# A change to a kernel

A Trainium2 kernel in raw Bass. Each change is traced through the code before it is run; then its result is given, and at the end why.

## The inputs

From the reference program:

~~~python
D_MODEL = 1024
BATCH = 1
SEQ = 512
DEPTH = 2
D_MIX = D_MODEL
D_A = D_MIX // 2
N_HEADS_A = 8
HEAD_DIM_A = D_A // N_HEADS_A
CHUNK = 128
D_B = D_MIX - D_A
N_GROUPS_B = 8
HYENA_ORDER = 2
N_PROJ_B = HYENA_ORDER + 1
SHORT_K = 3
IN_COLS = 2 * D_A + N_PROJ_B * D_B
FILTER_EMB = 33
FILTER_BANDS = (FILTER_EMB - 1) // 2
FILTER_WIDTH = 64
FILTER_OUT_SCALE = 0.1
DECAY_TARGET = 1e-2
FAST_DECAY_PCT = 0.3
SLOW_DECAY_PCT = 1.5
MAX_DECAY = math.log(DECAY_TARGET) / FAST_DECAY_PCT
MIN_DECAY = math.log(DECAY_TARGET) / SLOW_DECAY_PCT
D_FF = 2816
HALF_STEP = 0.5
RMS_EPS = 1e-6
LN_EPS = 1e-5
kernel_name = 'hybrid_gmlp_hyena_macaron_encoder'
_drawn_inputs = setup_inputs
def setup_inputs(seed: int = 0) -> dict:
    key = jax.random.key(seed)
    ks = iter(jax.random.split(key, 40))
    def nrm(shape, scale):
        return jax.random.normal(next(ks), shape, jnp.float32) * scale
    def gain(shape):
        return 1.0 + nrm(shape, 0.05)
    L = DEPTH
    return {
        'x': nrm((BATCH, SEQ, D_MODEL), 1.0),
        'ffn1_pre_g': gain((L, D_MODEL)),
        'ffn1_w_gate': nrm((L, D_MODEL, D_FF), D_MODEL ** -0.5),
        'ffn1_w_up': nrm((L, D_MODEL, D_FF), D_MODEL ** -0.5),
        'ffn1_w_down': nrm((L, D_FF, D_MODEL), D_FF ** -0.5),
        'ffn1_post_g': gain((L, D_MODEL)),
        'mix_pre_g': gain((L, D_MODEL)),
        'mix_w_in': nrm((L, D_MODEL, IN_COLS), D_MODEL ** -0.5),
        'gmlp_ln_g': gain((L, D_A)),
        'gmlp_ln_b': nrm((L, D_A), 0.02),
        'gmlp_w_s': nrm((L, N_HEADS_A, CHUNK, CHUNK), CHUNK ** -0.5),
        'gmlp_b_s': gain((L, N_HEADS_A, CHUNK)),
        'hy_conv_w': nrm((L, SHORT_K, N_PROJ_B * D_B), SHORT_K ** -0.5),
        'hy_conv_b': nrm((L, N_PROJ_B * D_B), 0.02),
        'hy_filt_w1': nrm((L, FILTER_EMB, FILTER_WIDTH), FILTER_EMB ** -0.5),
        'hy_filt_b1': nrm((L, FILTER_WIDTH), 0.1),
        'hy_filt_w2': nrm((L, FILTER_WIDTH, FILTER_WIDTH), FILTER_WIDTH ** -0.5),
        'hy_filt_b2': nrm((L, FILTER_WIDTH), 0.1),
        'hy_filt_w3': nrm((L, FILTER_WIDTH, FILTER_WIDTH), FILTER_WIDTH ** -0.5),
        'hy_filt_b3': nrm((L, FILTER_WIDTH), 0.1),
        'hy_filt_freq': gain((L, FILTER_WIDTH)),
        'hy_filt_w_out': nrm((L, FILTER_WIDTH, HYENA_ORDER * 2 * D_B), FILTER_OUT_SCALE * FILTER_WIDTH ** -0.5),
        'hy_skip': nrm((L, HYENA_ORDER, D_B), 0.5),
        'mix_w_out': nrm((L, D_MIX, D_MODEL), D_MIX ** -0.5),
        'mix_post_g': gain((L, D_MODEL)),
        'ffn2_pre_g': gain((L, D_MODEL)),
        'ffn2_w_gate': nrm((L, D_MODEL, D_FF), D_MODEL ** -0.5),
        'ffn2_w_up': nrm((L, D_MODEL, D_FF), D_MODEL ** -0.5),
        'ffn2_w_down': nrm((L, D_FF, D_MODEL), D_FF ** -0.5),
        'ffn2_post_g': gain((L, D_MODEL)),
    }
def setup_inputs(seed=0):
    import zlib
    import numpy as np
    out = dict(_drawn_inputs(seed))
    spreads = {}
    factors = {'gmlp_ln_b': 4.33}
    for name, (base, spread) in spreads.items():
        noise = np.random.default_rng([zlib.crc32(name.encode()), seed]).standard_normal(out[name].shape)
        drawn = base * np.exp(spread * noise) if base else spread * noise
        out[name] = __import__('jax').numpy.asarray(drawn.astype(out[name].dtype))
    for name, factor in factors.items():
        out[name] = (out[name] * factor).astype(out[name].dtype)
    return out
~~~

## The kernel

This version passes the check below. Parts that the changes do not touch are left out, as marked.

~~~python
from contextlib import ExitStack
import numpy as np
import concourse.bass as bass
from concourse import mybir
F32 = mybir.dt.float32
F32R = mybir.dt.float32r
I32 = mybir.dt.int32
ALU = mybir.AluOpType
ACT = mybir.ActivationFunctionType
P = 128
SEQ = 512
D_MODEL = 1024
D_FF = 2816
D_B = 512
HEADS = 8
HEAD_DIM = 64
DEPTH = 2
FILTER_EMB = 33
RMS_EPS = 1e-6
LN_EPS = 1e-5
KT = D_MODEL // P
FT = D_FF // P
NT = SEQ // P
HALF_SEQ = SEQ // 2
BLOCK = 1024
UP_BLOCKS = 2 * FT
DOWN_BLOCKS = FT // 2
FFN_BLOCKS = UP_BLOCKS + 2 * DOWN_BLOCKS
MIX_BLOCKS = 40
LAYER_BLOCKS = 2 * FFN_BLOCKS + MIX_BLOCKS
FFN_AT = (0, FFN_BLOCKS + MIX_BLOCKS)
MIX_AT = FFN_BLOCKS
RING = 4
AHEAD = 2
assert LAYER_BLOCKS % RING == 0 and UP_BLOCKS % RING == 0 and DOWN_BLOCKS == 11
PRE = (0, 16, 32)
CONV_W = 48
CONV_B = 84
FILT_B = 96
PARAMS = 100
PK_WS = 0
PK_LNG = 1024
PK_LNB = 1536
PK_BS = 2048
PK_W = 2560
PK_Z = 2944
PK_SKIP = 3456
PACK = 3968
ROUND = 1.5 * 2.0 ** 23
PI_BELOW = 3.1415925
TWO_PI = 6.283185307179586
MIX_STEPS = (
# ... lines 53 to 67 left out
BANK_SET = {"z": 0, "v": 4, "filter_sum0": 0, "u": 4, "filter_diff0": 0, "fold0": 0, "gmlp": 4,
# ... lines 69 to 72 left out
RESULTS = sum(s[3] for s in MIX_STEPS)
SIGNALLED = {"v": 3, "filter_sum": 4, "filter_diff": 4, "gmlp": 4, "inverse": 3}
STAGED = {"z": 1, "g1": 1, "g2": 1, "u": 1, "v": 4, "filter_sum": 4, "filter_diff": 4, "fold": 4,
          "kernel_cos": 2, "kernel_sin": 2, "forward_low": 4, "forward_high": 4, "inverse": 4}
VECTOR_LINKS = 173
def bank_set(kind, n):
    return BANK_SET[kind if kind in BANK_SET else f"{kind}{n}"]
def build_encoder(nc, blocks, xt, params, pack, filt_out, skip1, decay, squares, out):
    base = (nc.sbuf_base + 31) // 32 * 32
    place = [base]
    def sb(name, shape, dt=F32, at=None):
        size = 4 * int(np.prod(shape[1:]))
        if at is None:
# ... lines 86 to 89 left out
    h_hi = sb("h_hi", [P, KT, SEQ], F32R)
    h_lo = sb("h_lo", [P, KT, SEQ], F32R)
# ... lines 92 to 94 left out
    raw = sb("raw_blocks", [P, RING, BLOCK])
    w_hi = sb("block_hi", [P, RING, BLOCK], F32R)
    w_lo = sb("block_lo", [P, RING, BLOCK], F32R)
# ... lines 98 to 112 left out
    scale_b = sb("rms_scale", [P, SEQ])
    T = [sb(f"work{i}", [P, SEQ]) for i in range(4)]
    hid = sb("square_sum_or_filter_hidden", [P, SEQ])
    wo = sb("filter_out_weights", [P, D_B])
    ident = sb("identity", [P, P])
    ones = sb("ones", [P, P])
    par = sb("layer_params", [P, PARAMS])
# ... lines 120 to 126 left out
    with ExitStack() as ctx:
        bank = [ctx.enter_context(nc.psum_tensor(f"bank{i}", [P, SEQ], F32)) for i in range(8)]
        def sem(name):
            return ctx.enter_context(nc.semaphore(name))
        landed = [sem(f"block_landed{i}") for i in range(RING)]
        x_loaded = sem("x_loaded")
        tables_loaded = sem("tables_loaded")
        params_loaded = sem("params_loaded")
        pack_loaded = sem("pack_loaded")
# ... lines 136 to 139 left out
        block_hi = sem("block_hi_ready")
        block_split = sem("block_split")
        block_used = sem("block_used")
        x_ready = sem("x_updated")
        h_hi_ready = sem("h_hi_ready")
        h_ready = sem("h_split")
        square_ready = sem("square_ready")
        summed = sem("squares_summed")
        cols_ready = sem("mean_square_columns")
        diag_ready = sem("scale_diagonal")
        scale_ready = sem("scale_broadcast")
        par_ready = sem("params_scaled")
        bank_scaled = sem("gate_up_scaled")
        silu_ready = sem("silu_ready")
        hidden_ready = sem("hidden_ready")
# ... lines 155 to 157 left out
        chain = sem("vector_step")
# ... lines 159 to 180 left out
        def n_block(l, k):
            return l * LAYER_BLOCKS + k
        def n_landed(l, k):
            return (l * (LAYER_BLOCKS // RING) + (k // RING) + 1) * 16
        def n_tile(l, s, k):
            return l * 24 + (8 * s + k)
        def n_updated(l, s, k):
            return l * 24 + (8 * s + k + 1)
        def n_columns(l, s, post):
            return l * 6 + (2 * s + post + 1)
        def n_summed(l, s, post, k):
            return l * 42 + (7 * (2 * s + post) + k + 1)
        def n_square(l, s, post, k):
            return l * 48 + (16 * s + 8 * post + k)
        def n_norm(l, s, post):
            return l * 6 + (2 * s + post)
        def n_hidden(l, part, f):
            return l * (2 * FT) + (FT * part + f)
# ... lines 199 to 206 left out
        def n_read(l, e, i):
            return l * RESULTS + (base_of[e] + i)
        def n_staged(l, e, i):
            return l * staged_of[-1] + (staged_of[e] + i)
        def wait_block(eng, l, k):
            eng.wait_ge(block_used, n_block(l, k + 1) + RING)
# ... lines 213 to 220 left out
        def n_y_done(l, s, half, d):
            return l * 18 + (6 * s + 3 * half + d)
        def last_down(s, half):
            if s == 1:
                return MIX_AT + 35 + 4 * half
            return FFN_AT[s // 2] + UP_BLOCKS + (half + 1) * DOWN_BLOCKS - 1
# ... lines 227 to 234 left out
            return None
        @block.sync
        def _(sp):
            with sp.Fori(0, DEPTH * LAYER_BLOCKS // RING) as r:
                for j in range(RING):
                    sp.wait_ge(block_split, r * RING + (j + 1))
                    sp.dma_start(raw[:, j], blocks[r * RING + j]).then_inc(landed[j], 16)
            for k in range(KT):
                sp.wait_ge(x_ready, n_updated(DEPTH - 1, 2, k + 1))
                sp.dma_start(out[:, k], x[:, k]).then_inc(stored, 16)
            sp.wait_ge(stored, 16 * KT)
        @block.gpsimd
        def _(pool):
            pool.sem_inc(summed, 1)
            pool.dma_start(x[:, 0:4], xt[:, 0:4]).then_inc(x_loaded, 16)
            pool.dma_start(x[:, 4:8], xt[:, 4:8]).then_inc(x_loaded, 16)
            pool.dma_start(ident[:], squares[0]).then_inc(tables_loaded, 16)
            pool.dma_start(ones[:], squares[1]).then_inc(tables_loaded, 16)
            def sum_squares(l, s, post):
                pool.wait_ge(cols_ready, n_columns(l, s, post))
                for k in range(1, KT):
                    pool.wait_ge(square_ready, n_square(l, s, post, k + 1))
                    first = T[2][:] if k == 1 else hid[:]
                    if k > 1:
                        pool.wait_ge(summed, n_summed(l, s, post, k - 1))
                    nc.gpsimd.tensor_tensor(hid[:], first, T[2 + k % 2][:], ALU.add).then_inc(summed, 1)
            with pool.Fori(0, DEPTH) as l:
                pool.wait_ge(x_ready, n_updated(l, 0, 0))
                pool.sem_inc(load_go, 1)
                pool.dma_start(par[:], params[l]).then_inc(params_loaded, 16)
                sum_squares(l, 0, 0)
                sum_squares(l, 0, 1)
                wait_block(pool, l, last_down(0, 1))
                pool.sem_inc(load_go, 1)
                pool.dma_start(pk[:], pack[l]).then_inc(pack_loaded, 16)
                pool.dma_start(wo[:], filt_out[l * 2]).then_inc(filt_loaded, 16)
                sum_squares(l, 1, 0)
                pool.wait_ge(x_ready, n_updated(l, 0, 8))
                pool.sem_inc(load_go, 1)
                pool.dma_start(decay_sb[:], decay).then_inc(decay_loaded, 16)
                pool.wait_ge(pack_loaded, (l + 1) * 16)
                for t in range(NT):
                    pool.wait_ge(ln_centred, l * NT + (t + 1))
                    nc.gpsimd.tensor_tensor(v[:, t], v[:, t], pk[:, PK_LNG:PK_LNG + 512], ALU.mult)\
                        .then_inc(ln_chain, 1)
                    pool.wait_ge(ln_chain, l * NT + (t + 1))
                    nc.gpsimd.tensor_tensor(v[:, t], v[:, t], pk[:, PK_LNB:PK_LNB + 512], ALU.add)\
                        .then_inc(ln_ready, 1)
                e = MIX_STEPS.index(("filter_diff", 0, (), 4))
                wait_result(pool, l, e, 4)
                pool.sem_inc(load_go, 1)
                pool.dma_start(wo[:], filt_out[l * 2 + 1]).then_inc(filt_loaded, 16)
                e = MIX_STEPS.index(("g2", 3, (23,), 1))
                pool.wait_ge(result_read, n_read(l, e, 1))
                pool.sem_inc(load_go, 1)
                pool.dma_start(scale_b[0:1, :], skip1[l]).then_inc(skip_loaded, 16)
                sum_squares(l, 1, 1)
                sum_squares(l, 2, 0)
                sum_squares(l, 2, 1)
        @block.scalar
        def _(act):
            def split_hi(l, k, slot=None):
                slot = k % RING if slot is None else slot
                act.wait_ge(landed[slot], n_landed(l, k))
                act.wait_ge(block_used, n_block(l, k + 1))
                nc.scalar.activation(w_hi[:, slot], raw[:, slot], ACT.Copy).then_inc(block_hi, 1)
            def square_tile(l, s, post, k, src):
                act.wait_ge(summed, n_summed(l, s, post, max(k - 2, 1) if k >= 2 else 0))
                nc.scalar.activation(T[2 + k % 2][:], src, ACT.Square).then_inc(square_ready, 1)
            def before(l, s):
                for k in range(KT):
                    if s:
                        act.wait_ge(x_ready, n_updated(l, s - 1, k + 1))
                    nc.scalar.activation(h_hi[:, k], x[:, k], ACT.Copy,
                                         scale=par[:, PRE[s] + k:PRE[s] + k + 1]).then_inc(h_hi_ready, 1)
                    square_tile(l, s, 0, k, x[:, k])
            def after_half(l, s, half):
                for d in range(4):
                    k = 4 * half + d
                    if d < 3:
                        act.wait_ge(y_done, n_y_done(l, s, half, d + 1))
                    else:
                        wait_block(act, l, last_down(s, half))
                    if half == 0:
                        nc.scalar.activation(y[:, d], bank[4 + d][:], ACT.Copy)
                    square_tile(l, s, 1, k, bank[4 + d][:])
            def hidden(l, part, f):
                act.wait_ge(bank_scaled, n_hidden(l, part, f) * 2 + 1)
                nc.scalar.activation(T[1][:], T[0][:], ACT.Silu).then_inc(silu_ready, 1)
                act.wait_ge(hidden_ready, n_hidden(l, part, f) + 1)
                nc.scalar.activation(a_hi[:, f], T[3][:], ACT.Copy).then_inc(hidden_hi, 1)
            def ffn(l, part):
                k0 = FFN_AT[part]
                s = 2 * part
                for f in (0, 1):
                    split_hi(l, k0 + 2 * f + AHEAD)
                    split_hi(l, k0 + 2 * f + 1 + AHEAD)
                    hidden(l, part, f)
                with act.Fori(0, UP_BLOCKS // RING - 1) as i:
                    for f in (2, 3):
                        for b in (0, 1):
                            j = k0 + 2 * f + b + AHEAD
                            act.wait_ge(landed[j % RING],
                                        (l * (LAYER_BLOCKS // RING) + i + (j // RING + 1)) * 16)
                            act.wait_ge(block_used, l * LAYER_BLOCKS + i * RING + (j + 1))
                            nc.scalar.activation(w_hi[:, j % RING], raw[:, j % RING], ACT.Copy)\
                                .then_inc(block_hi, 1)
                        n = l * (2 * FT) + i * 2 + (FT * part + f)
                        act.wait_ge(bank_scaled, n * 2 + 1)
                        nc.scalar.activation(T[1][:], T[0][:], ACT.Silu).then_inc(silu_ready, 1)
                        act.wait_ge(hidden_ready, n + 1)
                        nc.scalar.activation(a_hi[:, i * 2 + f], T[3][:], ACT.Copy).then_inc(hidden_hi, 1)
                for half in (0, 1):
                    down(l, s, k0 + UP_BLOCKS + half * DOWN_BLOCKS, half)
            def down(l, s, k1, half):
                split_hi(l, k1 + AHEAD)
                with act.Fori(0, 2) as i:
                    for b in range(RING):
                        j = k1 + 1 + b + AHEAD
                        act.wait_ge(landed[j % RING],
                                    (l * (LAYER_BLOCKS // RING) + i + (j // RING + 1)) * 16)
                        act.wait_ge(block_used, l * LAYER_BLOCKS + i * RING + (j + 1))
                        nc.scalar.activation(w_hi[:, j % RING], raw[:, j % RING], ACT.Copy)\
                            .then_inc(block_hi, 1)
                for b in (9, 10):
                    if k1 + b + AHEAD < LAYER_BLOCKS:
                        split_hi(l, k1 + b + AHEAD)
                after_half(l, s, half)
            def mix_step(l, e):
                kind, n, blks, _ = MIX_STEPS[e]
# ... lines 365 to 422 left out
                elif kind == "cat_a":
                    for c in range(4):
                        act.wait_ge(gmlp_ready, l * 4 + (c + 1))
                        nc.scalar.activation(h_hi[:, c], u[:, c], ACT.Copy).then_inc(cat_hi, 1)
            def middle_tap(l, e, kind, n):
                c = n + {"z": 0, "g1": 4, "g2": 8}[kind]
                dst = {"z": zg2, "g1": g1, "g2": zg2}[kind]
                act.wait_ge(result_read, n_read(l, e, 1))
                nc.scalar.activation(dst[:, n], T[n % 2][:], ACT.Identity,
                                     bias=par[:, CONV_B + c:CONV_B + c + 1],
                                     scale=par[:, CONV_W + 12 + c:CONV_W + 13 + c]).then_inc(staged, 1)
            def cat_yb(l, c):
                act.wait_ge(gated, l * 4 + (c + 1))
                nc.scalar.activation(h_hi[:, 4 + c], T[c % 2][:], ACT.Copy).then_inc(cat_hi, 1)
            act.wait_ge(x_loaded, 32)
            with act.Fori(0, DEPTH) as l:
                act.wait_ge(params_loaded, (l + 1) * 16)
                act.wait_ge(x_ready, n_updated(l, 0, 0))
                split_hi(l, 0)
                split_hi(l, 1)
                before(l, 0)
                ffn(l, 0)
                before(l, 1)
                for e in range(len(MIX_STEPS)):
                    mix_step(l, e)
                for k in range(34, 40):
                    split_hi(l, MIX_AT + k + AHEAD)
                    if k == 35:
                        after_half(l, 1, 0)
                after_half(l, 1, 1)
                before(l, 2)
                ffn(l, 1)
        @block.vector
        def _(vec):
            links = [0]
            def link(l, ins):
                links[0] += 1
                ins.then_inc(chain, 1)
                vec.wait_ge(chain, l * VECTOR_LINKS + links[0])
            def split_lo(l, k, slot=None):
                slot = k % RING
                vec.wait_ge(block_hi, n_block(l, k + 1))
                nc.vector.tensor_tensor(w_lo[:, slot], raw[:, slot], w_hi[:, slot], ALU.subtract)\
                    .then_inc(block_split, 1)
            def h_low(l, s, k):
                vec.wait_ge(h_hi_ready, n_tile(l, s, k + 1))
                nc.vector.scalar_tensor_tensor(h_lo[:, k], x[:, k], par[:, PRE[s] + k:PRE[s] + k + 1],
                                               h_hi[:, k], ALU.mult, ALU.subtract).then_inc(h_ready, 1)
            def inverse_root(l, dst):
                guess = dst.bitcast(I32)
                link(l, nc.vector.tensor_scalar(guess, mean_sq[:].bitcast(I32), 1, None,
                                                ALU.logical_shift_right))
                link(l, nc.vector.tensor_scalar(guess, guess, -1, 0x5F3759DF, ALU.mult, ALU.add))
                for _ in range(3):
                    link(l, nc.vector.tensor_tensor(newton[:], dst, dst, ALU.mult))
                    link(l, nc.vector.scalar_tensor_tensor(newton[:], newton[:], -0.5, mean_sq[:],
                                                           ALU.mult, ALU.mult))
                    link(l, nc.vector.scalar_tensor_tensor(dst, newton[:], 1.5, dst, ALU.add, ALU.mult))
            def scale_columns(l, s, post):
                src = bank[2 if post else 4]
                vec.wait_ge(cols_ready, n_columns(l, s, post) + 1)
                link(l, nc.vector.tensor_scalar(mean_sq[:], src[:, 0:NT], 1.0 / D_MODEL, RMS_EPS,
                                                ALU.mult, ALU.add))
                inverse_root(l, rcol[:])
                nc.vector.tensor_tensor(
                    T[0][:].rearrange("p (t j) -> p t j", t=NT),
                    ident[:].unsqueeze(1).broadcast_to([P, NT, P]),
                    rcol[:].unsqueeze(2).broadcast_to([P, NT, P]), ALU.mult).then_inc(diag_ready, 1)
            def scale_tile(l, s, post):
                vec.wait_ge(scale_ready, n_norm(l, s, post) + 1)
                link(l, nc.vector.tensor_copy(scale_b[:], bank[3 if post else 5][:]))
            def update(l, s):
                scale_columns(l, s, 1)
                scale_tile(l, s, 1)
                for k in range(KT):
                    src = y[:, k] if k < 4 else bank[k][:]
                    g = PRE[s] + 8 + k
                    link(l, nc.vector.scalar_tensor_tensor(T[k % 2][:], src, par[:, g:g + 1], scale_b[:],
                                                           ALU.mult, ALU.mult))
                    nc.vector.tensor_tensor(x[:, k], x[:, k], T[k % 2][:], ALU.add).then_inc(x_ready, 1)
                    if s < 2 and k:
                        h_low(l, s + 1, k - 1)
                if s < 2:
                    h_low(l, s + 1, KT - 1)
            def gate(l, part, n, f, used_at):
                vec.wait_ge(block_used, used_at)
                nc.vector.tensor_tensor(T[0][:], bank[2 * (f % 2)][:], scale_b[:], ALU.mult)\
                    .then_inc(bank_scaled, 1)
            def hidden(l, part, n, f, f_at, used_at):
                vec.wait_ge(block_used, used_at)
                nc.vector.tensor_tensor(T[2][:], bank[2 * (f % 2) + 1][:], scale_b[:], ALU.mult)\
                    .then_inc(bank_scaled, 1)
                vec.wait_ge(silu_ready, n + 1)
                vec.wait_ge(bank_scaled, n * 2 + 2)
                nc.vector.tensor_tensor(T[3][:], T[1][:], T[2][:], ALU.mult).then_inc(hidden_ready, 1)
                vec.wait_ge(hidden_hi, n + 1)
                nc.vector.tensor_tensor(a_lo[:, f_at], T[3][:], a_hi[:, f_at], ALU.subtract)\
                    .then_inc(hidden_split, 1)
            def ffn(l, part):
                k0 = FFN_AT[part]
                s = 2 * part
                split_lo(l, k0 + 2)
                scale_columns(l, s, 0)
                split_lo(l, k0 + 3)
                scale_tile(l, s, 0)
                at = lambda b: n_block(l, k0 + b + 1) + RING
                gate(l, part, n_hidden(l, part, 0), 0, at(0))
                hidden(l, part, n_hidden(l, part, 0), 0, 0, at(1))
                split_lo(l, k0 + 4)
                gate(l, part, n_hidden(l, part, 1), 1, at(2))
                split_lo(l, k0 + 5)
                hidden(l, part, n_hidden(l, part, 1), 1, 1, at(3))
                with vec.Fori(0, UP_BLOCKS // RING - 1) as i:
                    for f in (2, 3):
                        n = l * (2 * FT) + i * 2 + (FT * part + f)
                        for b in (0, 1):
                            j = k0 + 2 * f + b + AHEAD
                            vec.wait_ge(block_hi, l * LAYER_BLOCKS + i * RING + (j + 1))
                            nc.vector.tensor_tensor(w_lo[:, j % RING], raw[:, j % RING], w_hi[:, j % RING],
                                                    ALU.subtract).then_inc(block_split, 1)
                            done = l * LAYER_BLOCKS + i * RING + (k0 + 2 * f + b + 1 + RING)
                            if b == 0:
                                gate(l, part, n, f, done)
                            else:
                                hidden(l, part, n, f, i * 2 + f, done)
                for half in (0, 1):
                    k1 = k0 + UP_BLOCKS + half * DOWN_BLOCKS
                    split_lo(l, k1 + AHEAD)
                    with vec.Fori(0, 2) as i:
                        for b in range(RING):
                            j = k1 + 1 + b + AHEAD
                            vec.wait_ge(block_hi, l * LAYER_BLOCKS + i * RING + (j + 1))
                            nc.vector.tensor_tensor(w_lo[:, j % RING], raw[:, j % RING], w_hi[:, j % RING],
                                                    ALU.subtract).then_inc(block_split, 1)
                    for b in (9, 10):
                        if k1 + b + AHEAD < LAYER_BLOCKS:
                            split_lo(l, k1 + b + AHEAD)
                update(l, s)
            def mlp_argument(l, m):
                vec.wait_ge(mlp_done, l * 3 + (m + 1))
# ... lines 563 to 569 left out
                if m == 2:
                    vec.wait_ge(mlp_sin, l * 3 + 3)
                    nc.vector.memset(hid[HEAD_DIM:P, 0:1], 0.0).then_inc(hid_ready, 1)
            def mix_step(l, e):
                kind, n, blks, _ = MIX_STEPS[e]
# ... lines 575 to 698 left out
            def projection(l, e, kind, n, src):
                c = n + {"z": 0, "g1": 4, "g2": 8}[kind]
                dst = {"z": zg2, "g1": g1, "g2": zg2}[kind]
                wait_result(vec, l, e, 1)
                nc.vector.tensor_tensor(T[n % 2][:], src[:], scale_b[:], ALU.mult).then_inc(result_read, 1)
                vec.wait_ge(staged, n_staged(l, e, 1))
                link(l, nc.vector.scalar_tensor_tensor(
# ... lines 706 to 709 left out
                    dst[:, n, 0:SEQ - 1], ALU.mult, ALU.add))
            nc.vector.sem_inc(block_split, RING)
            nc.vector.sem_inc(x_ready, 1)
            vec.wait_ge(x_loaded, 32)
            vec.wait_ge(tables_loaded, 32)
            with vec.Fori(0, DEPTH) as l:
                vec.wait_ge(params_loaded, (l + 1) * 16)
                for s in (0, 2):
                    g = PRE[s] + 8
                    link(l, nc.vector.tensor_scalar(par[:, g:g + 8], par[:, g:g + 8], 0.5, None, ALU.mult))
                split_lo(l, 0)
                split_lo(l, 1)
                for k in range(KT):
                    h_low(l, 0, k)
                ffn(l, 0)
                for e in range(len(MIX_STEPS)):
                    mix_step(l, e)
# ... lines 727 to 732 left out
        def _(pe):
            def three(dst, w, m, start, stop):
                nc.tensor.matmul(dst, w[0], m[0], start=start, stop=False)
                nc.tensor.matmul(dst, w[0], m[1], start=False, stop=False)
                return nc.tensor.matmul(dst, w[1], m[0], start=False, stop=stop)
            def w_part(slot, a, b):
                return w_hi[:, slot, a:b], w_lo[:, slot, a:b]
            def h_part(k, a=0, b=SEQ):
                return h_hi[:, k, a:b], h_lo[:, k, a:b]
            def have_block(l, k):
                pe.wait_ge(block_split, n_block(l, k + 1) + RING)
            def column_tile(l, k, dst, first_of=None):
                have_block(l, k)
                slot = k % RING
                for t in range(KT):
                    if first_of is not None:
                        pe.wait_ge(h_ready, n_tile(l, first_of, t + 1))
                    ins = three(dst, w_part(slot, t * P, (t + 1) * P), h_part(t), t == 0, t == KT - 1)
                return ins
            def columns(l, s, post):
                pe.wait_ge(summed, n_summed(l, s, post, 7))
                dst = bank[2 if post else 4]
                for t in range(NT):
                    ins = nc.tensor.matmul(dst[:, t:t + 1], hid[:, t * P:(t + 1) * P], ones[:, 0:1],
                                           start=True, stop=True)
                ins.then_inc(cols_ready, 1)
            def spread(l, s, post):
                pe.wait_ge(diag_ready, n_norm(l, s, post) + 1)
                nc.tensor.matmul(bank[3 if post else 5][:], ones[:], T[0][:], start=True, stop=True)\
                    .then_inc(scale_ready, 1)
            def used(ins):
                ins.then_inc(block_used, 1)
            def ffn(l, part):
                k0 = FFN_AT[part]
                s = 2 * part
                for b in range(RING):
                    used(column_tile(l, k0 + b, bank[b][:], s if b == 0 else None))
                    if b == 1:
                        columns(l, s, 0)
                    if b == 2:
                        spread(l, s, 0)
                with pe.Fori(0, UP_BLOCKS // RING - 1) as i:
                    for b in range(RING):
                        f, up = b // 2, b % 2
                        pe.wait_ge(bank_scaled, l * (4 * FT) + i * 4 + (2 * FT * part + b + 1))
                        pe.wait_ge(block_split, l * LAYER_BLOCKS + i * RING + (k0 + RING + b + 1 + RING))
                        slot = (k0 + b) % RING
                        dst = bank[2 * f + up][:]
                        for t in range(KT):
                            ins = three(dst, w_part(slot, t * P, (t + 1) * P), h_part(t), t == 0, t == KT - 1)
                        used(ins)
                for half in (0, 1):
                    k1 = k0 + UP_BLOCKS + half * DOWN_BLOCKS
                    down_block(l, s, k1, 0, half, True, False, hidden_pair, n_hidden(l, part, 2))
                    with pe.Fori(0, 2) as i:
                        for b in range(RING):
                            j = k1 + 1 + b
                            pe.wait_ge(block_split, l * LAYER_BLOCKS + i * RING + (j + 1 + RING))
                            if half == 0:
                                pe.wait_ge(hidden_split, l * (2 * FT) + i * (2 * RING) + (FT * part + 2 * b + 4))
                            for d in range(4):
                                for t in range(2):
                                    f_at = i * (2 * RING) + (2 * b + 2 + t)
                                    ins = three(bank[4 + d][:],
                                                w_part(j % RING, t * 512 + d * P, t * 512 + (d + 1) * P),
                                                (a_hi[:, f_at], a_lo[:, f_at]), False, False)
                            used(ins)
                    down_block(l, s, k1 + 9, 9, half, False, False, hidden_pair, n_hidden(l, part, 20))
                    down_block(l, s, k1 + 10, 10, half, False, True, hidden_pair, n_hidden(l, part, 22))
                columns(l, s, 1)
                spread(l, s, 1)
            def hidden_pair(f):
                return a_hi[:, f], a_lo[:, f]
# ... lines 806 to 819 left out
            def mix_step(l, e):
# ... lines 821 to 823 left out
                def free(b):
                    prev = last_in_bank(e, b)
                    if prev is not None:
                        pe.wait_ge(result_read, l * RESULTS + (prev + 1))
                if kind in ("z", "u", "g1", "g2"):
                    free(first + n)
                    ins = column_tile(l, MIX_AT + blks[0], bank[first + n][:],
                                      1 if kind == "z" and n == 0 else None)
                    used(ins)
                    if kind == "z" and n == 1:
                        columns(l, 1, 0)
                    if kind == "z" and n == 2:
                        spread(l, 1, 0)
                elif kind == "v":
                    for j, k in enumerate(blks):
                        have_block(l, MIX_AT + k)
# ... lines 840 to 981 left out
def kernel(**inputs):
# ... lines 983 to 985 left out
    L = DEPTH
# ... lines 987 to 991 left out
    def row_blocks(w):
        n = w.shape[0] // (2 * P)
        return w.reshape(n, 2, P, 512).transpose(0, 2, 1, 3).reshape(n, P, BLOCK)
    blocks = np.empty((L, LAYER_BLOCKS, P, BLOCK), np.float32)
    for l in range(L):
        for part in (0, 1):
            k0 = part * (FFN_BLOCKS + MIX_BLOCKS)
# ... lines 999 to 1017 left out
        first, second = row_blocks(w[:, 0:512]), row_blocks(w[:, 512:1024])
        mix[30:32], mix[34:36], mix[36:40] = first[0:2], first[2:4], second
    params = np.empty((L, PARAMS, P), np.float32)
    for l in range(L):
# ... lines 1022 to 1025 left out
        params[l, CONV_B:CONV_B + 12] = a["hy_conv_b"][l].reshape(12, P)
        for i, name in enumerate(("b1", "b2", "b3", "freq")):
            params[l, FILT_B + i] = np.tile(a["hy_filt_" + name][l], 2)
    pack = np.zeros((L, P, PACK), np.float32)
    filt_out = np.empty((L, 2, P, D_B), np.float32)
    for l in range(L):
        pack[l, :, PK_WS:PK_WS + 1024] = a["gmlp_w_s"][l].transpose(2, 0, 1).reshape(P, HEADS * P)
# ... lines 1033 to 1044 left out
        filt_out[l] = w.transpose(1, 2, 0, 3).reshape(2, P, D_B)
    x_t = a["x"][0].T.reshape(KT, P, SEQ).transpose(1, 0, 2)
    arrays = {
        "blocks": blocks.reshape(L * LAYER_BLOCKS, P, BLOCK),
        "x_in": x_t,
        "params": params.transpose(0, 2, 1),
        "pack": pack,
# ... lines 1052 to 1058 left out
    args = [nc.dram_tensor(k, w.shape, F32, kind="ExternalInput").ap() for k, w in arrays.items()]
    out = nc.dram_tensor("out_t", (P, KT, SEQ), F32, kind="ExternalOutput").ap()
# ... lines 1061 to 1065 left out
~~~

## The check

Each version is built for the chip and then run in the instruction-level simulator with its race detector on. The run must end, and the outputs must be finite and agree with the reference within bounds. A version can fail by a data race, a semaphore race, a deadlock, NaN or inf, wrong values, a read of memory that it has not written, or a refusal by the build. The simulator fills memory that was never written with NaN and refuses most reads of bytes that still belong to an earlier tile.

## Change 1, to the kernel above

~~~diff
--- before.py
+++ after.py
@@ -31,13 +31,15 @@
 FFN_AT = (0, FFN_BLOCKS + MIX_BLOCKS)
 MIX_AT = FFN_BLOCKS
 RING = 4
-AHEAD = 2
+AHEAD = 3
+PADDING = RING
 assert LAYER_BLOCKS % RING == 0 and UP_BLOCKS % RING == 0 and DOWN_BLOCKS == 11
 PRE = (0, 16, 32)
 CONV_W = 48
 CONV_B = 84
 FILT_B = 96
-PARAMS = 100
+NEXT_PRE = 100
+PARAMS = 108
 PK_WS = 0
 PK_LNG = 1024
 PK_LNB = 1536
@@ -74,7 +76,7 @@
 SIGNALLED = {"v": 3, "filter_sum": 4, "filter_diff": 4, "gmlp": 4, "inverse": 3}
 STAGED = {"z": 1, "g1": 1, "g2": 1, "u": 1, "v": 4, "filter_sum": 4, "filter_diff": 4, "fold": 4,
           "kernel_cos": 2, "kernel_sin": 2, "forward_low": 4, "forward_high": 4, "inverse": 4}
-VECTOR_LINKS = 173
+VECTOR_LINKS = 170
 def bank_set(kind, n):
     return BANK_SET[kind if kind in BANK_SET else f"{kind}{n}"]
 def build_encoder(nc, blocks, xt, params, pack, filt_out, skip1, decay, squares, out):
@@ -129,7 +131,7 @@
         def sem(name):
             return ctx.enter_context(nc.semaphore(name))
         landed = [sem(f"block_landed{i}") for i in range(RING)]
-        x_loaded = sem("x_loaded")
+        x_loaded = [sem(f"x_loaded{i}") for i in range(4)]
         tables_loaded = sem("tables_loaded")
         params_loaded = sem("params_loaded")
         pack_loaded = sem("pack_loaded")
@@ -148,7 +150,7 @@
         cols_ready = sem("mean_square_columns")
         diag_ready = sem("scale_diagonal")
         scale_ready = sem("scale_broadcast")
-        par_ready = sem("params_scaled")
+        scale_copied = sem("scale_in_sbuf")
         bank_scaled = sem("gate_up_scaled")
         silu_ready = sem("silu_ready")
         hidden_ready = sem("hidden_ready")
@@ -189,7 +191,7 @@
         def n_columns(l, s, post):
             return l * 6 + (2 * s + post + 1)
         def n_summed(l, s, post, k):
-            return l * 42 + (7 * (2 * s + post) + k + 1)
+            return l * 36 + (6 * (2 * s + post) + k + 1)
         def n_square(l, s, post, k):
             return l * 48 + (16 * s + 8 * post + k)
         def n_norm(l, s, post):
@@ -235,7 +237,7 @@
             return None
         @block.sync
         def _(sp):
-            with sp.Fori(0, DEPTH * LAYER_BLOCKS // RING) as r:
+            with sp.Fori(0, (DEPTH * LAYER_BLOCKS + PADDING) // RING) as r:
                 for j in range(RING):
                     sp.wait_ge(block_split, r * RING + (j + 1))
                     sp.dma_start(raw[:, j], blocks[r * RING + j]).then_inc(landed[j], 16)
@@ -246,23 +248,27 @@
         @block.gpsimd
         def _(pool):
             pool.sem_inc(summed, 1)
-            pool.dma_start(x[:, 0:4], xt[:, 0:4]).then_inc(x_loaded, 16)
-            pool.dma_start(x[:, 4:8], xt[:, 4:8]).then_inc(x_loaded, 16)
+            pool.dma_start(par[:], params[0]).then_inc(params_loaded, 16)
             pool.dma_start(ident[:], squares[0]).then_inc(tables_loaded, 16)
             pool.dma_start(ones[:], squares[1]).then_inc(tables_loaded, 16)
             def sum_squares(l, s, post):
                 pool.wait_ge(cols_ready, n_columns(l, s, post))
-                for k in range(1, KT):
+                for k in range(1, KT - 1):
                     pool.wait_ge(square_ready, n_square(l, s, post, k + 1))
                     first = T[2][:] if k == 1 else hid[:]
                     if k > 1:
                         pool.wait_ge(summed, n_summed(l, s, post, k - 1))
                     nc.gpsimd.tensor_tensor(hid[:], first, T[2 + k % 2][:], ALU.add).then_inc(summed, 1)
+            for k in range(1, KT - 1):
+                pool.wait_ge(square_ready, k + 1)
+                if k > 1:
+                    pool.wait_ge(summed, k)
+                nc.gpsimd.tensor_tensor(hid[:], T[2][:] if k == 1 else hid[:], T[2 + k % 2][:], ALU.add)\
+                    .then_inc(summed, 1)
             with pool.Fori(0, DEPTH) as l:
-                pool.wait_ge(x_ready, n_updated(l, 0, 0))
+                pool.wait_ge(h_ready, n_tile(l, 0, 8))
                 pool.sem_inc(load_go, 1)
                 pool.dma_start(par[:], params[l]).then_inc(params_loaded, 16)
-                sum_squares(l, 0, 0)
                 sum_squares(l, 0, 1)
                 wait_block(pool, l, last_down(0, 1))
                 pool.sem_inc(load_go, 1)
@@ -291,6 +297,7 @@
                 sum_squares(l, 1, 1)
                 sum_squares(l, 2, 0)
                 sum_squares(l, 2, 1)
+                sum_squares(l + 1, 0, 0)
         @block.scalar
         def _(act):
             def split_hi(l, k, slot=None):
@@ -299,15 +306,20 @@
                 act.wait_ge(block_used, n_block(l, k + 1))
                 nc.scalar.activation(w_hi[:, slot], raw[:, slot], ACT.Copy).then_inc(block_hi, 1)
             def square_tile(l, s, post, k, src):
-                act.wait_ge(summed, n_summed(l, s, post, max(k - 2, 1) if k >= 2 else 0))
+                if k < 2:
+                    act.wait_ge(cols_ready, n_columns(l, s, post))
+                else:
+                    act.wait_ge(summed, n_summed(l, s, post, max(k - 2, 1)))
                 nc.scalar.activation(T[2 + k % 2][:], src, ACT.Square).then_inc(square_ready, 1)
-            def before(l, s):
+            def before(l, s, gain):
+                after = (l, s + 1) if s < 2 else (l + 1, 0)
+                act.wait_ge(scale_ready, n_norm(l, s, 1) + 1)
+                nc.scalar.activation(scale_b[:], bank[3][:], ACT.Copy).then_inc(scale_copied, 1)
                 for k in range(KT):
-                    if s:
-                        act.wait_ge(x_ready, n_updated(l, s - 1, k + 1))
+                    act.wait_ge(x_ready, n_updated(l, s, k + 1))
                     nc.scalar.activation(h_hi[:, k], x[:, k], ACT.Copy,
-                                         scale=par[:, PRE[s] + k:PRE[s] + k + 1]).then_inc(h_hi_ready, 1)
-                    square_tile(l, s, 0, k, x[:, k])
+                                         scale=par[:, gain + k:gain + k + 1]).then_inc(h_hi_ready, 1)
+                    square_tile(*after, 0, k, x[:, k])
             def after_half(l, s, half):
                 for d in range(4):
                     k = 4 * half + d
@@ -357,8 +369,7 @@
                         nc.scalar.activation(w_hi[:, j % RING], raw[:, j % RING], ACT.Copy)\
                             .then_inc(block_hi, 1)
                 for b in (9, 10):
-                    if k1 + b + AHEAD < LAYER_BLOCKS:
-                        split_hi(l, k1 + b + AHEAD)
+                    split_hi(l, k1 + b + AHEAD)
                 after_half(l, s, half)
             def mix_step(l, e):
                 kind, n, blks, _ = MIX_STEPS[e]
@@ -434,15 +445,23 @@
             def cat_yb(l, c):
                 act.wait_ge(gated, l * 4 + (c + 1))
                 nc.scalar.activation(h_hi[:, 4 + c], T[c % 2][:], ACT.Copy).then_inc(cat_hi, 1)
-            act.wait_ge(x_loaded, 32)
+            for i in range(4):
+                act.dma_start(x[:, 2 * i:2 * i + 2], xt[:, 2 * i:2 * i + 2]).then_inc(x_loaded[i], 16)
+            act.wait_ge(params_loaded, 16)
+            for k in range(KT):
+                if k in (0, 1, 2):
+                    act.wait_ge(landed[k], 16)
+                    nc.scalar.activation(w_hi[:, k], raw[:, k], ACT.Copy).then_inc(block_hi, 1)
+                if k % 2 == 0:
+                    act.wait_ge(x_loaded[k // 2], 16)
+                nc.scalar.activation(h_hi[:, k], x[:, k], ACT.Copy, scale=par[:, k:k + 1]).then_inc(h_hi_ready, 1)
+                if k >= 2:
+                    act.wait_ge(summed, max(k - 2, 1) + 1)
+                nc.scalar.activation(T[2 + k % 2][:], x[:, k], ACT.Square).then_inc(square_ready, 1)
             with act.Fori(0, DEPTH) as l:
-                act.wait_ge(params_loaded, (l + 1) * 16)
-                act.wait_ge(x_ready, n_updated(l, 0, 0))
-                split_hi(l, 0)
-                split_hi(l, 1)
-                before(l, 0)
                 ffn(l, 0)
-                before(l, 1)
+                act.wait_ge(params_loaded, (l + 2) * 16)
+                before(l, 0, PRE[1])
                 for e in range(len(MIX_STEPS)):
                     mix_step(l, e)
                 for k in range(34, 40):
@@ -450,8 +469,9 @@
                     if k == 35:
                         after_half(l, 1, 0)
                 after_half(l, 1, 1)
-                before(l, 2)
+                before(l, 1, PRE[2])
                 ffn(l, 1)
+                before(l, 2, NEXT_PRE)
         @block.vector
         def _(vec):
             links = [0]
@@ -464,9 +484,9 @@
                 vec.wait_ge(block_hi, n_block(l, k + 1))
                 nc.vector.tensor_tensor(w_lo[:, slot], raw[:, slot], w_hi[:, slot], ALU.subtract)\
                     .then_inc(block_split, 1)
-            def h_low(l, s, k):
-                vec.wait_ge(h_hi_ready, n_tile(l, s, k + 1))
-                nc.vector.scalar_tensor_tensor(h_lo[:, k], x[:, k], par[:, PRE[s] + k:PRE[s] + k + 1],
+            def h_low(n, k, gain):
+                vec.wait_ge(h_hi_ready, n)
+                nc.vector.scalar_tensor_tensor(h_lo[:, k], x[:, k], par[:, gain + k:gain + k + 1],
                                                h_hi[:, k], ALU.mult, ALU.subtract).then_inc(h_ready, 1)
             def inverse_root(l, dst):
                 guess = dst.bitcast(I32)
@@ -493,17 +513,19 @@
                 link(l, nc.vector.tensor_copy(scale_b[:], bank[3 if post else 5][:]))
             def update(l, s):
                 scale_columns(l, s, 1)
-                scale_tile(l, s, 1)
+                vec.wait_ge(scale_ready, n_norm(l, s, 1) + 1)
+                gain = (PRE[1], PRE[2], NEXT_PRE)[s]
                 for k in range(KT):
-                    src = y[:, k] if k < 4 else bank[k][:]
+                    if k == 4:
+                        vec.wait_ge(scale_copied, l * 3 + (s + 1))
+                    src, scale = (y[:, k], bank[3][:]) if k < 4 else (bank[k][:], scale_b[:])
                     g = PRE[s] + 8 + k
-                    link(l, nc.vector.scalar_tensor_tensor(T[k % 2][:], src, par[:, g:g + 1], scale_b[:],
+                    link(l, nc.vector.scalar_tensor_tensor(T[k % 2][:], src, par[:, g:g + 1], scale,
                                                            ALU.mult, ALU.mult))
                     nc.vector.tensor_tensor(x[:, k], x[:, k], T[k % 2][:], ALU.add).then_inc(x_ready, 1)
-                    if s < 2 and k:
-                        h_low(l, s + 1, k - 1)
-                if s < 2:
-                    h_low(l, s + 1, KT - 1)
+                    if k:
+                        h_low(n_tile(l, s + 1, k), k - 1, gain)
+                h_low(n_tile(l, s + 1, KT), KT - 1, gain)
             def gate(l, part, n, f, used_at):
                 vec.wait_ge(block_used, used_at)
                 nc.vector.tensor_tensor(T[0][:], bank[2 * (f % 2)][:], scale_b[:], ALU.mult)\
@@ -521,16 +543,16 @@
             def ffn(l, part):
                 k0 = FFN_AT[part]
                 s = 2 * part
-                split_lo(l, k0 + 2)
+                split_lo(l, k0 + 3)
                 scale_columns(l, s, 0)
-                split_lo(l, k0 + 3)
+                split_lo(l, k0 + 4)
                 scale_tile(l, s, 0)
                 at = lambda b: n_block(l, k0 + b + 1) + RING
                 gate(l, part, n_hidden(l, part, 0), 0, at(0))
                 hidden(l, part, n_hidden(l, part, 0), 0, 0, at(1))
-                split_lo(l, k0 + 4)
+                split_lo(l, k0 + 5)
                 gate(l, part, n_hidden(l, part, 1), 1, at(2))
-                split_lo(l, k0 + 5)
+                split_lo(l, k0 + 6)
                 hidden(l, part, n_hidden(l, part, 1), 1, 1, at(3))
                 with vec.Fori(0, UP_BLOCKS // RING - 1) as i:
                     for f in (2, 3):
@@ -545,6 +567,10 @@
                                 gate(l, part, n, f, done)
                             else:
                                 hidden(l, part, n, f, i * 2 + f, done)
+                if part == 0:
+                    vec.wait_ge(params_loaded, (l + 2) * 16)
+                    for g in (PRE[0] + 8, PRE[2] + 8):
+                        link(l, nc.vector.tensor_scalar(par[:, g:g + 8], par[:, g:g + 8], 0.5, None, ALU.mult))
                 for half in (0, 1):
                     k1 = k0 + UP_BLOCKS + half * DOWN_BLOCKS
                     split_lo(l, k1 + AHEAD)
@@ -555,8 +581,7 @@
                             nc.vector.tensor_tensor(w_lo[:, j % RING], raw[:, j % RING], w_hi[:, j % RING],
                                                     ALU.subtract).then_inc(block_split, 1)
                     for b in (9, 10):
-                        if k1 + b + AHEAD < LAYER_BLOCKS:
-                            split_lo(l, k1 + b + AHEAD)
+                        split_lo(l, k1 + b + AHEAD)
                 update(l, s)
             def mlp_argument(l, m):
                 vec.wait_ge(mlp_done, l * 3 + (m + 1))
@@ -710,17 +735,14 @@
                     dst[:, n, 0:SEQ - 1], ALU.mult, ALU.add))
             nc.vector.sem_inc(block_split, RING)
             nc.vector.sem_inc(x_ready, 1)
-            vec.wait_ge(x_loaded, 32)
             vec.wait_ge(tables_loaded, 32)
+            for k in range(KT):
+                if k in (0, 1, 2):
+                    vec.wait_ge(block_hi, k + 1)
+                    nc.vector.tensor_tensor(w_lo[:, k], raw[:, k], w_hi[:, k], ALU.subtract)\
+                        .then_inc(block_split, 1)
+                h_low(k + 1, k, 0)
             with vec.Fori(0, DEPTH) as l:
-                vec.wait_ge(params_loaded, (l + 1) * 16)
-                for s in (0, 2):
-                    g = PRE[s] + 8
-                    link(l, nc.vector.tensor_scalar(par[:, g:g + 8], par[:, g:g + 8], 0.5, None, ALU.mult))
-                split_lo(l, 0)
-                split_lo(l, 1)
-                for k in range(KT):
-                    h_low(l, 0, k)
                 ffn(l, 0)
                 for e in range(len(MIX_STEPS)):
                     mix_step(l, e)
@@ -741,20 +763,32 @@
                 return h_hi[:, k, a:b], h_lo[:, k, a:b]
             def have_block(l, k):
                 pe.wait_ge(block_split, n_block(l, k + 1) + RING)
-            def column_tile(l, k, dst, first_of=None):
+            def first_tiles(l, s, k, dsts):
+                for j in range(3):
+                    have_block(l, k + j)
+                for t in range(KT):
+                    pe.wait_ge(h_ready, n_tile(l, s, t + 1))
+                    for j, dst in enumerate(dsts):
+                        ins = three(dst, w_part((k + j) % RING, t * P, (t + 1) * P), h_part(t), t == 0, t == KT - 1)
+                        if t == KT - 1:
+                            used(ins)
+            def column_tile(l, k, dst, spread_of=None):
                 have_block(l, k)
                 slot = k % RING
                 for t in range(KT):
-                    if first_of is not None:
-                        pe.wait_ge(h_ready, n_tile(l, first_of, t + 1))
                     ins = three(dst, w_part(slot, t * P, (t + 1) * P), h_part(t), t == 0, t == KT - 1)
+                    if t == 5 and spread_of is not None:
+                        spread(l, spread_of, 0)
                 return ins
             def columns(l, s, post):
-                pe.wait_ge(summed, n_summed(l, s, post, 7))
+                pe.wait_ge(summed, n_summed(l, s, post, 6))
+                pe.wait_ge(square_ready, n_square(l, s, post, KT))
                 dst = bank[2 if post else 4]
                 for t in range(NT):
-                    ins = nc.tensor.matmul(dst[:, t:t + 1], hid[:, t * P:(t + 1) * P], ones[:, 0:1],
-                                           start=True, stop=True)
+                    nc.tensor.matmul(dst[:, t:t + 1], hid[:, t * P:(t + 1) * P], ones[:, 0:1],
+                                     start=True, stop=False)
+                    ins = nc.tensor.matmul(dst[:, t:t + 1], T[3][:, t * P:(t + 1) * P], ones[:, 0:1],
+                                           start=False, stop=True)
                 ins.then_inc(cols_ready, 1)
             def spread(l, s, post):
                 pe.wait_ge(diag_ready, n_norm(l, s, post) + 1)
@@ -765,12 +799,9 @@
             def ffn(l, part):
                 k0 = FFN_AT[part]
                 s = 2 * part
-                for b in range(RING):
-                    used(column_tile(l, k0 + b, bank[b][:], s if b == 0 else None))
-                    if b == 1:
-                        columns(l, s, 0)
-                    if b == 2:
-                        spread(l, s, 0)
+                first_tiles(l, s, k0, [bank[b][:] for b in range(3)])
+                columns(l, s, 0)
+                used(column_tile(l, k0 + 3, bank[3][:], s))
                 with pe.Fori(0, UP_BLOCKS // RING - 1) as i:
                     for b in range(RING):
                         f, up = b // 2, b % 2
@@ -826,14 +857,13 @@
                     if prev is not None:
                         pe.wait_ge(result_read, l * RESULTS + (prev + 1))
                 if kind in ("z", "u", "g1", "g2"):
+                    if kind == "z" and n < 3:
+                        if n == 0:
+                            first_tiles(l, 1, MIX_AT, [bank[b][:] for b in range(3)])
+                            columns(l, 1, 0)
+                        return
                     free(first + n)
-                    ins = column_tile(l, MIX_AT + blks[0], bank[first + n][:],
-                                      1 if kind == "z" and n == 0 else None)
-                    used(ins)
-                    if kind == "z" and n == 1:
-                        columns(l, 1, 0)
-                    if kind == "z" and n == 2:
-                        spread(l, 1, 0)
+                    used(column_tile(l, MIX_AT + blks[0], bank[first + n][:], 1 if kind == "z" else None))
                 elif kind == "v":
                     for j, k in enumerate(blks):
                         have_block(l, MIX_AT + k)
@@ -992,7 +1022,8 @@
     def row_blocks(w):
         n = w.shape[0] // (2 * P)
         return w.reshape(n, 2, P, 512).transpose(0, 2, 1, 3).reshape(n, P, BLOCK)
-    blocks = np.empty((L, LAYER_BLOCKS, P, BLOCK), np.float32)
+    stream = np.zeros((L * LAYER_BLOCKS + PADDING, P, BLOCK), np.float32)
+    blocks = stream[:L * LAYER_BLOCKS].reshape(L, LAYER_BLOCKS, P, BLOCK)
     for l in range(L):
         for part in (0, 1):
             k0 = part * (FFN_BLOCKS + MIX_BLOCKS)
@@ -1026,6 +1057,7 @@
         params[l, CONV_B:CONV_B + 12] = a["hy_conv_b"][l].reshape(12, P)
         for i, name in enumerate(("b1", "b2", "b3", "freq")):
             params[l, FILT_B + i] = np.tile(a["hy_filt_" + name][l], 2)
+        params[l, NEXT_PRE:NEXT_PRE + 8] = a["ffn1_pre_g"][min(l + 1, L - 1)].reshape(KT, P)
     pack = np.zeros((L, P, PACK), np.float32)
     filt_out = np.empty((L, 2, P, D_B), np.float32)
     for l in range(L):
@@ -1045,7 +1077,7 @@
         filt_out[l] = w.transpose(1, 2, 0, 3).reshape(2, P, D_B)
     x_t = a["x"][0].T.reshape(KT, P, SEQ).transpose(1, 0, 2)
     arrays = {
-        "blocks": blocks.reshape(L * LAYER_BLOCKS, P, BLOCK),
+        "blocks": stream,
         "x_in": x_t,
         "params": params.transpose(0, 2, 1),
         "pack": pack,
~~~

### Trace

1. The diff, hunk by hunk.
- Constants: `AHEAD` 2 to 3, `PADDING = 4`, `PARAMS` 100 to 108 (32 bytes a partition), `VECTOR_LINKS` 173 to 170.
- Semaphores: `x_loaded` becomes four, and `par_ready` becomes `scale_copied`.
- `n_summed`: 6 adds per norm, 36 per layer.
- Sync: 348/4 = 87 rounds.
- Pool: early `par` load, prelude sum, loop wait on `h_ready`, and an added `sum_squares(l + 1, 0, 0)`.
- Act: `square_tile` waits on `cols_ready` for k < 2; `before` copies bank 3 to `scale_b`; x loads and a prelude are added; splits at the end of a layer are unconditional.
- Vector: `h_low` takes a count and a gain; `update` reads bank 3 for k < 4; prelude added, halving moved.
- PE: `first_tiles` into banks 0 to 2; `columns` adds a second matmul on `T[3]`; `spread` moves inside tile b = 3.
- Host: padded stream and `NEXT_PRE` gains.

2. Does every block still get split exactly once? The prelude splits 0, 1, 2. In `ffn`, k0+3 to k0+6 follow. The loop gives `j = k0 + 2*f + b + 3`, so k0+7 to k0+10 at i=0 and up to k0+46 at i=9. `down` takes k0+47, then k1+4 to k1+11, then k1+12 and k1+13; half 1 starts at k1+14. Part 0 ends at 68 = `MIX_AT`+2. The printed tail, k = 34 to 39, ends at `MIX_AT`+42 = 108, which is part 1's k0+2. Part 1 ends at 174, the next layer's block 2. The count is continuous where printed.

3. The last layer splits blocks 344 to 346. `stream` has 348 rows, zero filled. Sync round 86 waits for `block_split` 345 to 348; with the initial 4 these mean blocks 340 to 343 are split. `n_landed(1, 172)` is (43+43+1)*16, matching the 87th load of slot 0. No access leaves the array. `blocks` is a reshape of a contiguous slice, so host writes reach `stream`.

4. Can the deeper lookahead stall `ffn`? `split_hi(k0+4)` waits for block k0 used, and `first_tiles` needs only blocks k0 to k0+2, split already. Vector splits k0+3, then waits for columns; PE tile b=3 needs that split and `diag_ready`, which vector issues before `split_lo(k0+4)`. Act's k0+5 and k0+6 need blocks k0+1 and k0+2 used. In the loop, j = k0+8 needs block k0+4, which needs only split 4 and `bank_scaled` 1. In `down`, k1+13 needs block k1+9, split long before. No cycle.

5. Mix steps use the same constant, but their split lines and most of `MIX_STEPS` are left out. One place deserves a question: blocks 30 and 31 multiply the concatenated tiles. If act split ahead for both before its `cat_a` copies in the same step, block 34 would wait on block 30, which would wait on those copies. Whether `cat_a` carries these blocks is unseen; this remains open. In the printed tail, k=35 splits block 38, which waits on block 34, not on `after_half`.

6. Squares. Initial `summed` is 1, and prelude adds 1 to 6 make it 7 = `n_summed(0,0,0,6)`. The layer then runs (0,1), (1,0), (1,1), (2,0), (2,1), (next 0,0): 36 adds. Tile 7 stays in `T[3]`. `columns` waits on `summed` 6 and `square_ready` 8, so both operands exist. Tile k=7 overwrites tile 5 after add 5; k=2 waits on add 1.

7. Who protects `T[3]` from the next writer? For squares, `cols_ready` with `n_columns(l,s,post)`, which counts every earlier columns call. For `hidden`, vector's wait `n_columns(l, s, 0) + 1` in `scale_columns` comes first. The final `sum_squares(2,0,0)` is fed by `before(1, 2, NEXT_PRE)`, so pool does not hang.

8. `columns` numerics: column t starts with `start=True` and is followed at once by its accumulating matmul. The Trainium skill's PSUM page says a start clears bits over the bank, not data. Column t is finished before column t+1 clears, so all sums survive. `first_tiles` interleaves groups in three separate banks, so they do not clear one another.

9. `par`. The prelude load reaches 16 and act waits for it; vector's read follows through `h_hi_ready`. Pool reloads after `h_ready` 8, or 32 for l=1, which is exactly the last `h_low` using `NEXT_PRE`. Loads reach 32 and 48; act and vector wait `(l + 2) * 16` before halving and before `PRE[1]`. Post gains 8:16 and 40:48 are halved once per load.

10. Links: three `scale_tile` calls leave the three updates; two halving links merely move. 173 − 3 = 170.

11. `scale_b`. Act writes it after `scale_ready`; vector waits `l * 3 + (s + 1)` on `scale_copied` before k=4. `scale_tile` rewrites it later on the vector queue, after that wait. Gate readers of the old value finished behind `bank_scaled`, before the new diagonal.

12. Bank 3 is now read by act's copy and by vector's k = 0 to 3 after one signal, with nothing ordering the copy against the reads at k = 0 and 1. Is that a fault? The data are unchanged, so two reads cannot alter each other in the memory model; both follow PE's write through `scale_ready`. On silicon the Trainium skill's PSUM page says concurrent ScalarE and VectorE reads of one bank and quadrant raise a collision. The check could report that as a bank conflict; whether its detector counts read against read is not shown. This is the principal risk.

13. Next writers of the banks. `first_tiles` writes 0 to 2 after `h_ready`; vector's bank 2 read is linked earlier. Bank 3 is written by tile b=3 after tile 8 is ready, behind vector's wait on `scale_copied`. Columns write bank 4 and spread bank 5 after the linked reads at k=4 and k=5. Each vector instruction has at most one PSUM tensor: `y` with bank 3, or bank k with `scale_b`.

14. Mix `z`: n=0 makes three tiles, n=1 and 2 return, and n=3 spreads. Block numbers and `used` counts match if the z steps come first on blocks 0 to 3, as their old roles in the norm suggest. `x_loaded[i]` is waited for at even k, and vector and pool reach x only through act's signals.

15. Weighing: all visible counts, slots and orders close. The riskiest new access is the shared read of bank 3; its producer is closed by `act.wait_ge(scale_ready, n_norm(l, s, 1) + 1)` and vector's equal wait, and its next writer by `scale_copied`. A bank-conflict report there and an unseen mix stall remain possible; the forecast is that the version passes.

Verdict before the run: it passes the check (chance of passing: 64 in 100).

### Result

The version failed with a data race.

~~~text
PsumBankConflict: PSUM bank conflict (core 0): Activation READ(bank3) and the earlier DVE READ(bank3) both use PSUM bank 3, partitions 0-31, and nothing orders them: the earlier instruction is DVE instruction #195 and engine Activation is only synchronized with DVE instructions through #194.
Prior Instruction I-2403 : DVE TensorScalarPtr wait:S[scale_broadcast]>=R[DVE_tmp_2067] out=[dt.float32@work0_70_set:[[512, 128], [1, 512]]] in=[dt.float32@y_first_half_52_set:[[2048, 128], [1, 512]], dt.float32@layer_params_78_set+8:[[108, 128], [1, 1]], dt.float32@bank3_set:[[512, 128], [1, 512]]] op0=AluOpType.mult reverse0=False op1=AluOpType.mult reverse1=False apply_transpose=False is_tensor_scalar_addr=False is_scalar_tensor_tensor=True is_tensor_tensor_scan=False negate_second_output=False  update:S[vector_step]++1
Current Instruction I-900 : ACT Activation wait:S[scale_broadcast]>=R[Activation_tmp_778] out=[dt.float32@rms_scale_69_set:[[512, 128], [1, 512]]] in=[dt.float32@bank3_set:[[512, 128], [1, 512]], 0, 1, 0] func=ActivationFunctionType.Copy  update:S[scale_in_sbuf]++1
~~~

## Trying a fix

Step 12 found this fault: DVE #195 is the `scalar_tensor_tensor` reading `bank[3]`, and the Activation is the copy counted by `scale_copied`. A repair must order the copy after all four vector reads; `x_ready` for tile 3 does that and keeps those direct reads.

~~~diff
--- before.py
+++ after.py
@@ -314,8 +314,9 @@
             def before(l, s, gain):
                 after = (l, s + 1) if s < 2 else (l + 1, 0)
-                act.wait_ge(scale_ready, n_norm(l, s, 1) + 1)
-                nc.scalar.activation(scale_b[:], bank[3][:], ACT.Copy).then_inc(scale_copied, 1)
                 for k in range(KT):
                     act.wait_ge(x_ready, n_updated(l, s, k + 1))
+                    if k == 3:
+                        act.wait_ge(scale_ready, n_norm(l, s, 1) + 1)
+                        nc.scalar.activation(scale_b[:], bank[3][:], ACT.Copy).then_inc(scale_copied, 1)
                     nc.scalar.activation(h_hi[:, k], x[:, k], ACT.Copy,
                                          scale=par[:, gain + k:gain + k + 1]).then_inc(h_hi_ready, 1)
~~~

At k = 3 the `x_ready` count covers vector's fourth addition, which follows the linked read of `bank[3]`, so no vector read can meet the copy. Vector then needs only the `h_hi` of tile 2 and `scale_copied`, neither of which waits on its k = 4, so no cycle forms. The counts stay the same. A second fault may hide in the unprinted mix steps, where the deeper lookahead moves splits; this is the main remaining risk. Chance of passing: 77 in 100.

The patched version passed the check.

The run confirms that act's copy, placed behind `x_ready` for tile 3, removes the reported conflict; nothing was run on a chip. This cures the fault: both engines still read bank 3, now in order. It gives up the overlap of the copy with vector's first two updates, and tile 4 still waits for it, as it did in change 1. The retained `scale_ready` wait is already covered by `x_ready`. The stall feared in the unprinted mix steps did not appear. The try's "must order the copy after all four vector reads" is too strict: a vector wait on `scale_copied` before its first read of `bank[3]` would order the two readers the other way round, though that was not run.

## Why change 1 failed

The Trainium skill's PSUM page gives the rule: ScalarE and VectorE may not use one bank and quadrant at once, reads against reads included. Before the change vector alone read this result, through `scale_tile`, so no second reader needed ordering. A run on a chip would be harmed when the reads overlap: that page reports an error status and wrong data for colliding reads.

The trace in hindsight. Step 12 found the exact pair and then let it go. It argued that "two reads cannot alter each other in the memory model" and that "whether its detector counts read against read is not shown". The page cited there includes reads against reads, and the check counts a data race as a failure. With `scale_ready` as the only common wait and the first `scale_copied` wait at `if k == 4:`, nothing in the printed code kept the two reads apart.

Step 15 repeated the error: its closing lines order bank 3's writer before and after the reads, never the two reads against each other.

The counts recomputed in steps 2, 3, 6 and 10 hold. In step 9, "halved once per load" is true only of the two loads inside the loop: the early load of `par` is never halved, and its post gains are not used. The mix stall left open in step 5 did not prevent the patched version, which keeps `AHEAD = 3`, from passing.

To carry over. When a change lets a second engine use a PSUM bank in the same 32-partition quadrant, look for waits that order the two uses, directly or through other engines; a shared wait on the producer alone leaves a bank conflict even when both only read.
